# A change to a kernel

A Trainium2 kernel in raw Bass. Each change is traced through the code before it is run; then its result is given, and at the end why.

## The inputs

From the reference program:

~~~python
D_MODEL = 1024
BATCH = 1
SEQ = 1024
DEPTH = 2
HEAD_DIM = 64
Q_HEADS = 8
KV_HEADS = 2
GROUP = Q_HEADS // KV_HEADS
ATTN_WIDTH = Q_HEADS * HEAD_DIM
KV_WIDTH = KV_HEADS * HEAD_DIM
WINDOW = 128
BLOCK = 128
POOL_WIDTH = D_MODEL - ATTN_WIDTH
POOL_WINDOWS = (2, 4, 8, 16)
POOL_GROUPS = len(POOL_WINDOWS)
POOL_GC = POOL_WIDTH // POOL_GROUPS
EVEN_IN = ATTN_WIDTH + 2 * KV_WIDTH + ATTN_WIDTH + POOL_WIDTH + POOL_WIDTH
EVEN_MIX = ATTN_WIDTH + POOL_WIDTH
CONV_WIDTH = D_MODEL
CONV_K = 31
ODD_IN = 3 * CONV_WIDTH
EPS = 1e-6
NEG = -1e30
N_EVEN = (DEPTH + 1) // 2
N_ODD = DEPTH // 2
DEPTH_2 = 1
N_META = 16
D_MIX = D_MODEL
D_ATTN = D_MIX // 2
N_ATTN_HEADS = D_ATTN // HEAD_DIM
D_CONV = D_MIX - D_ATTN
N_CONV_GROUPS = D_CONV // HEAD_DIM
CONV_WIDTH_2 = 3
D_FF = 4 * D_MODEL
Q_BLOCK = 128
EPS_2 = 1e-5
NEG_INF = -1e30
D_IN_PROJ = 3 * D_ATTN + N_ATTN_HEADS + 3 * D_CONV
_drawn_inputs = setup_inputs
def setup_inputs(seed=0):
    out = dict(first_inputs(seed))
    for name, value in second_inputs(seed + 1).items():
        if name != "x":
            out[name + "_2"] = value
    return out
def setup_inputs(seed=0):
    import zlib
    import numpy as np
    out = dict(_drawn_inputs(seed))
    spreads = {}
    factors = {'a_sinks': 3.003,
     'c_ln_b': 3.596,
     'norm_mix_g_2': 3.249,
     'out_norm_g_2': 40.784,
     'norm_mlp_g_2': 12.432,
     'final_norm_g_2': 19.163}
    for name, (base, spread) in spreads.items():
        noise = np.random.default_rng([zlib.crc32(name.encode()), seed]).standard_normal(out[name].shape)
        drawn = base * np.exp(spread * noise) if base else spread * noise
        out[name] = __import__('jax').numpy.asarray(drawn.astype(out[name].dtype))
    for name, factor in factors.items():
        out[name] = (out[name] * factor).astype(out[name].dtype)
    return out
~~~

## The kernel

This version passes the check below. Parts that the changes do not touch are left out, as marked.

~~~python
from contextlib import ExitStack
import concourse.bass as bass
from concourse import mybir
ALU = mybir.AluOpType
ACT = mybir.ActivationFunctionType
AX = mybir.AxisListType
F32 = mybir.dt.float32
F32R = mybir.dt.float32r
BF16 = mybir.dt.bfloat16
I32 = mybir.dt.int32
P = 128
S = 1024
D = 1024
KD = D // P
NB = S // P
HALF = 512
HD = 64
HEADS = 8
GROUP = 4
# ... lines 20 to 25 stand in the diff
WINDOWS = (2, 4, 8, 16)
EPS_A, EPS_B = 1e-6, 1e-5
QK_SCALE = HD ** -0.5
C_IN0 = 0
C_OUT0 = C_IN0 + 18
C_IN1 = C_OUT0 + KD
C_OUT1 = C_IN1 + 3 * KD
C_IN2 = C_OUT1 + KD
C_OUT2 = C_IN2 + 25
C_MLP = C_OUT2 + KD
FG = 4
NG = DF // (FG * P)
C_END = C_MLP + 2 * NG * FG
Q0, K0, V0, U0, GB0, GA0 = 0, 4, 5, 6, 10, 14
USE0 = KD
USE_MLP = USE0 + C_MLP
SP_IN0, SP_OUT0, SP_IN1, SP_OUT1, SP_IN2, SP_MLP = range(6)
G_PRE0, G_POST0, G_PRE1, G_POST1, G_DWB, G_LNG, G_LNB, G_MIX, G_OUTN, G_MLP = range(10)
NGAIN = 10
N_PRE0, N_POST0, N_PRE1, N_LN, N_POST1, N_MIX, N_MLP = range(7)
NORM_EPS = (EPS_A, EPS_A, EPS_A, EPS_A, EPS_A, EPS_B, EPS_B)
class Signal:
# ... lines 48 to 50 left out
    def by(self, ins):
        self.n += 1
        ins.then_inc(self.sem, 1)
        return self.n
def pieces(lo, hi):
    while lo < hi:
        end = min(hi, (lo // HALF + 1) * HALF)
        yield lo, end
        lo = end
def build(nc, x, meta, weights, gains, taps, pool_w, pool_scale, conv_w, b_f, sinks, final_g, out):
    with ExitStack() as ctx:
        top = [-(-nc.sbuf_base // 64) * 64]
        def fixed(name, shape, dt=F32):
            t = nc.alloc_sbuf_tensor_at(name, shape, dt, offset=top[0])
            size = 2 if dt == BF16 else 4
            for n in shape[1:]:
                size *= n
            top[0] += -(-size // 32) * 32
            return t
        def at(name, shape, offset, dt=F32):
            return nc.alloc_sbuf_tensor_at(name, shape, dt, offset=offset)
# ... lines 72 to 85 stand in the diff
        MASKB = fixed("MASKB", [P, P], BF16)
        COLSEL = fixed("COLSEL", [P, 15])
        ROWSEL = fixed("ROWSEL", [8, 8, P])
        GAINS = fixed("GAINS", [P, NGAIN, KD])
        PSCALE = fixed("PSCALE", [P, 4])
        CONVW = fixed("CONVW", [P, 4, 3])
# ... lines 92 to 107 stand in the diff
        SSUM = at("SSUM", [P, S], area + 61440 + 8192)
        P0 = at("P0", [P, 18, S], area)
        PAD = [at(f"PAD{n}", [P, 16 + S], area + 65024 + 4160 * n) for n in range(2)]
        PW = at("PW", [P, 4, P], area + 73728)
        VT0 = at("VT0", [P, NB, P], o_xh)
        BIAS = at("BIAS", [P, HEADS, 2 * P], o_xh + 4096)
        YT0 = at("YT0", [P, 2, GROUP * HD], o_xh + 12288)
        SS0 = at("SS0", [P, 2, GROUP, 2 * P], o_xl)
        PT0 = at("PT0", [P, 2 * GROUP, P], o_xl + 8192)
        G1 = at("G1", [P, KD, TAPS - 1 + S], area)
# ... lines 118 to 124 stand in the diff
        K2 = at("K2", [P, 4, L], area)
        KL2 = at("KL2", [P, 4, L], area, F32R)
        CU = at("CU", [P, 4, L], area + 16640)
        Q2 = at("Q2", [P, 4, S], area + 33280)
        QL2 = at("QL2", [P, 4, S], area + 33280, F32R)
        VF = [at(f"VF{n}", [P, L], area + 49664 + 4160 * n) for n in range(2)]
        T2 = [at(f"T2_{n}", [P, L], area + 49664 + 4160 * n) for n in range(2)]
        CUMH = at("CUMH", [8, L], area + 57984, F32R)
        CUML = at("CUML", [8, L], area + 53824, F32R)
# ... lines 134 to 140 stand in the diff
        KE = [[at(f"KE{r}{e}", [P, LP], o_m[r] + 4608 * e, F32R) for e in range(2)] for r in range(2)]
        QE = [[at(f"QE{r}{e}", [P, S], o_m[r] + 9216 + 4096 * e, F32R) for e in range(2)] for r in range(2)]
        o_s = (o_xh, o_xh + 12800)
        KK = [at(f"KK{e}", [P, LP], o_s[e], F32R) for e in range(2)]
        QQ = [at(f"QQ{e}", [P, S], o_s[e] + 4608, F32R) for e in range(2)]
        QM = [at(f"QM{e}", [P, S], o_s[e] + 8704, F32R) for e in range(2)]
# ... lines 147 to 153 stand in the diff
        CVL = at("CVL", [P, 4, L], area + 16640, F32R)
        XD = nc.dram_tensor("x_kept", (P, KD, S), F32, kind="Internal").ap()
        CUMD = nc.dram_tensor("cum_rows", (HEADS, 2, L), F32, kind="Internal").ap()
        AH = at("AH", [P, 2, FG, S], area, F32R)
        AL = at("AL", [P, 2, FG, S], area + 32768, F32R)
        TM = at("TM", [P, 2, S], area + 65536)
        GFIN = at("GFIN", [P, D], o_xh)
        OT = at("OT", [P, 2, D], o_xh + 4096)
        OSQ = at("OSQ", [P, D], o_xh + 12288)
        PS = ctx.enter_context(nc.psum_tensor("PS", [P, 8 * HALF], F32))
        def slot(n):
            return PS[:, (n % 2) * S:(n % 2 + 1) * S]
        def bank(b, n=1):
            return PS[:, b * HALF:(b + n) * HALF]
# ... lines 168 to 177 left out
        consts = sem("consts")
        psum_full = sem("psum_full")
        evacuated = sem("evacuated")
        x_hi = sem("x_hi")
# ... lines 182 to 270 left out
        I_C, I_B, I_F, I_V, I_K, I_Q = 0, 8, 12, 13, 17, 21
# ... lines 272 to 295 left out
        def _(sp):
# ... lines 297 to 302 left out
            def keep_x():
                sp.wait_ge(x_split, KD * (SP_IN2 + 1))
# ... lines 305 to 313 left out
            def extended(c):
# ... lines 315 to 320 left out
                for e in range(2):
                    own, first = slice(HD * e, HD * (e + 1)), HD * (1 - e)
                    sp.dma_start(KE[r][e][own, 0:L].bitcast(F32), KH2[own, :].bitcast(F32)).then_inc(ext_in[r], 16)
                    sp.dma_start(QE[r][e][own, :].bitcast(F32), QH2[own, :].bitcast(F32)).then_inc(ext_in[r], 16)
                    sp.dma_start(KE[r][e][first:first + 2, 0:L].bitcast(F32), CUMD[2 * c + e]).then_inc(ext_in[r], 16)
            def slots(h):
# ... lines 327 to 333 left out
                sp.dma_start(KK[e][own, 0:L].bitcast(F32), KH2[own, :].bitcast(F32)).then_inc(slot_in[e], 16)
                sp.dma_start(KK[e][other, 0:L].bitcast(F32), KL2[own, c, :].bitcast(F32)).then_inc(slot_in[e], 16)
# ... lines 336 to 349 left out
            for c in range(C_IN2 + 6):
                load(c)
            keep_x()
            for c in range(C_IN2 + 6, C_IN2 + I_F + 6):
                load(c)
            keep_cum()
            for c in range(C_IN2 + I_F + 6, C_OUT2):
# ... lines 357 to 372 left out
            sp.wait_ge(psum_full, USE_MLP + 4 + 12 * (NG - 1))
# ... lines 374 to 380 left out
        def _(pool):
            made = Signal(consts)
            def const(ins):
                pool.wait_ge(made.sem, made.by(ins))
            g = nc.gpsimd
            const(g.memset(IDENT[:], 0.0))
            const(g.affine_select(out=IDENT[:], in_=IDENT[:], compare_op=ALU.not_equal, fill=1.0, base=0,
                                  pattern=[[-1, P]], channel_multiplier=1))
            const(g.memset(COLSEL[:], 0.0))
            const(g.memset(COLSEL[:, 7:8], 1.0))
# ... lines 391 to 396 stand in the diff
            const(g.memset(GROUPS[0:HD, 0:HD], 1.0))
            const(g.memset(GROUPS[HD:P, HD:P], 1.0))
            const(g.tensor_copy(IDENTB[:], IDENT[:]))
            const(g.memset(MASKB[:], 0.0))
            const(g.affine_select(out=MASKB[:], in_=MASKB[:], compare_op=ALU.is_ge, fill=NEG, base=0,
                                  pattern=[[-1, P]], channel_multiplier=1))
            for t in range(16):
                const(g.memset(INVC[:, t:t + 1], 1.0 / (t + 1)))
            const(g.iota(DIST[:], pattern=[[8, 2 * P]], base=-8 * P, channel_multiplier=-8,
                         allow_small_or_imprecise_dtypes=True))
            const(g.affine_select(out=DIST[:], in_=DIST[:], compare_op=ALU.is_ge, fill=NEG, base=P,
                                  pattern=[[-1, 2 * P]], channel_multiplier=1))
            const(g.affine_select(out=DIST[:], in_=DIST[:], compare_op=ALU.is_ge, fill=NEG, base=-1,
                                  pattern=[[1, 2 * P]], channel_multiplier=-1))
            def split(c, u):
# ... lines 412 to 414 left out
                g.tensor_tensor(WL[:, u, :], WRAW[:, u, :], WH[:, u, :].bitcast(F32), ALU.subtract)\
                    .then_inc(w_ready, 1)
            freed = [USE0 + c + 1 for c in range(C_MLP)]
# ... lines 418 to 424 left out
            def init(ins):
                pool.wait_ge(inited.sem, inited.by(ins))
            def ones_and_zeros(t, e):
                first = HD * (1 - e)
                t = t[first:first + HD, :]
# ... lines 430 to 432 left out
            def init_extended(r):
                for e in range(2):
                    first = HD * (1 - e)
                    init(g.memset(KE[r][e][:, L:LP].bitcast(F32), 0.0))
                    init(g.memset(KE[r][e][first:first + HD, :].bitcast(F32), 1.0))
# ... lines 438 to 444 left out
            for c in range(C_END):
                if c >= 2:
                    pool.wait_ge(psum_full, freed[c - 2])
                split(c, c % 2)
                if c == C_IN2 + I_F + 1:
                    pool.wait_ge(x_kept, 32)
                    g.memset(VX[:, :, :, HD:2 * HD], 1.0).then_inc(vx_init, 1)
                    pool.wait_ge(vx_init, 1)
                    for n in range(2):
                        own = slice(HD * n, HD * (n + 1))
                        other = slice(HD * (1 - n), HD * (2 - n))
                        init(g.memset(HN[own, n, :], 1.0 / HD))
                        init(g.memset(HN[other, n, :], EPS_B / HD))
                if c == C_IN2 + I_K + 1:
# ... lines 459 to 461 left out
                if c == C_OUT2:
                    pool.wait_ge(psum_full, USE0 + C_OUT2)
# ... lines 464 to 470 left out
        def _(pe):
            full = Signal(psum_full)
            def transposes_in():
                pe.wait_ge(consts, 2)
                for k in range(KD):
                    if k >= 2:
                        pe.wait_ge(evacuated, k - 1)
                    for b in range(NB):
                        if k == 0:
                            pe.wait_ge(x_in[b], 16)
                        last = nc.tensor.transpose(slot(k)[:, b * P:(b + 1) * P],
                                                   XTOK[:, b, k * P:(k + 1) * P], IDENT[:])
                    full.by(last)
            def three(dst, wh, wl, xh, xl, first, last, cols=None):
                for n, (w, v) in enumerate(((wh, xh), (wh, xl), (wl, xh))):
                    for a, b in cols or ((0, HALF), (HALF, S)):
                        m = nc.tensor.matmul(dst[:, a:b], w, v[:, a:b], start=first and n == 0,
                                             stop=last and n == 2)
                return m
            def chunk(c, i, sp, meta_dst=None):
                u = c % 2
                use = USE0 + c
                n = 0 if i is None else i * 2
                pe.wait_ge(w_ready, n + (c + 1))
                pe.wait_ge(evacuated, n + (use - 1))
                for k in range(KD):
# ... lines 497 to 508 stand in the diff
                    norm(norm_n)
                    c, n = c + 2, n - 2
                with pe.Fori(0, n // 2) as i:
                    for u in range(2):
# ... lines 513 to 522 stand in the diff
                for b in range(NB):
                    m = nc.tensor.matmul(bank(6, 2)[:, b * P:(b + 1) * P], ROWSEL[:, b, :], RR[:],
                                         start=True, stop=True)
                m.then_inc(n_wide, 1)
            def block0():
                pe.wait_ge(evacuated, USE0 + V0 + 1)
# ... lines 529 to 531 left out
                pe.wait_ge(evacuated, USE0 + C_OUT0)
                pe.wait_ge(small_in, 16 * 6)
                for g in range(4):
# ... lines 535 to 537 left out
                    for h in range(2):
                        m = nc.tensor.matmul(slot(g)[:, h * HALF:(h + 1) * HALF], PW[:, g, :],
                                             P0[:, U0 + g, h * HALF:(h + 1) * HALF], start=True, stop=True)
# ... lines 541 to 543 left out
                def scores(t):
                    n, half = divmod(t, 2)
                    r = half * HD
# ... lines 547 to 549 left out
                    for j in range(GROUP):
                        m = nc.tensor.matmul(slot(t)[:, j * 2 * P + k0:(j + 1) * 2 * P],
                                             P0[r:r + HD, Q0 + j, n * P:(n + 1) * P],
                                             P0[r:r + HD, K0, (n - 1) * P + k0:(n + 1) * P],
# ... lines 554 to 634 left out
            def value_turn(n):
                c, g = divmod(n, 3)
                b = 6 + n % 2
                if g == 0:
                    pe.wait_ge(evacuated, USE0 + C_IN2 + I_V + c + 1)
# ... lines 640 to 647 left out
            def scores(n):
                h, half, tiles, width, first, last = unit2(n)
                r, e = (h // 2) % 2, h % 2
                if n == 0:
                    pe.wait_ge(evacuated, USE0 + C_OUT2)
# ... lines 653 to 657 left out
                for j, q0, a, w in tiles:
                    dst = bank((0, 1, 5)[n % 3])[:, a:a + w]
# ... lines 660 to 719 left out
            def out2(n, ks):
# ... lines 721 to 723 left out
                pe.wait_ge(evacuated, use - 1)
# ... lines 725 to 735 left out
                if ks[-1] == ORDER2[-1]:
                    m.then_inc(psum_full, 1)
            def mlp():
                def first_kind(c, use, g, i=None):
                    for j in range(FG):
# ... lines 741 to 745 left out
                        pe.wait_ge(evacuated, n_u + (uu - 1))
# ... lines 747 to 750 left out
                        m.then_inc(psum_full, 1)
                def second_kind(c, use, g, i=None):
                    gp = g % 2
                    for j in range(FG):
# ... lines 755 to 757 left out
                        for e in range(2):
                            uu = use + 2 * j + e
                            pe.wait_ge(evacuated, n_u + (uu - 1))
                            for k in range(FG):
                                pe.wait_ge(a_split, n_g + (FG * g + k + 1))
                                w0 = (e * FG + k) * P
                                m = three(slot(uu), WH[:, cc % 2, w0:w0 + P], WL[:, cc % 2, w0:w0 + P],
                                          AH[:, gp, k, :], AL[:, gp, k, :], k == 0, k == FG - 1)
                            m.then_inc(psum_full, 1)
# ... lines 767 to 778 left out
            def turn_out(use):
                for b in range(NB):
                    pe.wait_ge(evacuated, use)
                    if b >= 2:
                        pe.wait_ge(o_ready, b - 1)
                    for k in range(KD):
                        m = nc.tensor.transpose(slot(use + b)[:, k * P:(k + 1) * P], X[:, k, b * P:(b + 1) * P], IDENT[:])
# ... lines 786 to 793 left out
            norm(N_LN)
            dense(C_OUT1, KD, SP_OUT1)
            norm(N_POST1)
            meta_in2()
            pe.wait_ge(m_split, 1)
# ... lines 799 to 809 stand in the diff
                    for t in range(3):
# ... lines 811 to 820 stand in the diff
                if 1 <= n <= 2:
                    for i in range(4 * n - 4, 4 * n):
                        max_tile(0, i)
            max_turn(0)
            for i in range(NB):
# ... lines 826 to 833 left out
                out2(n, ORDER2)
            turn_out(mlp())
        @block.scalar
        def _(act):
# ... lines 838 to 848 stand in the diff
                if k >= 2:
                    act.wait_ge(sq_added, (KD - 1) * n + max(1, k - 2))
# ... lines 851 to 857 stand in the diff
                hi(SP_IN0, k, X[:, k, :], G_PRE0)
            for k in range(KD):
                square(N_PRE0, k, X[:, k, :])
            norm(N_PRE0)
            for c in range(8):
                act.wait_ge(evacuated, USE0 + GB0 + c + 1)
                g = P0[:, GB0 + c, :]
                nc.scalar.activation(g, g, ACT.Silu).then_inc(gate_done, 1)
            for t in range(UNITS0 + 1):
# ... lines 867 to 875 left out
                if t >= 1:
# ... lines 877 to 879 left out
                    if t <= 2:
                        for j in range(GROUP):
                            ins = nc.scalar.copy(PT0[:, 2 * j + 1, :], bank(4, 2)[:, (2 * j + 1) * P:(2 * j + 2) * P])
                    else:
                        ins = nc.scalar.copy(PT0[:].rearrange("p a b -> p (a b)"), bank(4, 2))
                    ins.then_inc(pt0_copied, 1)
# ... lines 886 to 890 left out
            def post(c, n_norm, sp, gain, between=None):
                for k in range(KD):
                    act.wait_ge(evacuated, USE0 + c + k + 1)
                    square(n_norm, k, Y[:, k, :])
                norm(n_norm)
                if between is not None:
                    between()
                for k in range(KD):
                    act.wait_ge(x_new, KD * (n_norm == N_POST1) + k + 1)
                    hi(sp, k, X[:, k, :], gain)
# ... lines 901 to 904 left out
            for c in range(KD):
                act.wait_ge(evacuated, USE0 + C_IN1 + 3 * c + 2)
                nc.scalar.activation(T1[0][:], T1[0][:], ACT.Sigmoid).then_inc(b_sig, 1)
                act.wait_ge(evacuated, USE0 + C_IN1 + 3 * c + 3)
# ... lines 909 to 913 left out
            for k in range(KD):
                act.wait_ge(cn_ready, k + 1)
                g = G1[:, k, TAPS - 1:]
                nc.scalar.activation(g, g, ACT.Silu, bias=GAINS[:, G_LNB, k:k + 1]).then_inc(cn_silu, 1)
# ... lines 918 to 922 left out
            act.wait_ge(evacuated, USE0 + C_OUT1 + 1)
            act.dma_start(XMT[:], meta).then_inc(meta_in, 16)
            def meta_rms():
                act.wait_ge(meta_in, 16)
                act.wait_ge(astep.sem, astep.by(nc.scalar.activation(XMS[:], XMT[:], ACT.Square,
                                                                    accum_out=SMALL[0:META, 72:73])))
                nc.scalar.activation(SMALL[0:META, 73:74], SMALL[0:META, 72:73], ACT.Sqrt, scale=1.0 / D,
# ... lines 930 to 936 stand in the diff
            for c in range(4):
                if c == 0:
                    act.wait_ge(step_b.sem, 4)
                nc.scalar.activation(Q2[:, c, :], CU[:, c, META:], ACT.Square).then_inc(yc_sq, 1)
            def value_taken(n):
# ... lines 942 to 945 left out
                if g < 2:
                    out = VX[:, 4 * g:4 * g + 4, c, :].rearrange("p a (b d) -> p a b d", b=3)[:, :, 0:3:2, :]
                    src = bank(6 + n % 2).rearrange("p (a b d) -> p a b d", a=4, b=2)
                else:
                    out = VX[0:META, NB, c, :].rearrange("p (b d) -> p b d", b=3)[:, 0:3:2, :]
                    src = bank(6 + n % 2)[0:META, 0:P].rearrange("p (b d) -> p b d", b=2)
                nc.scalar.activation(out, src, ACT.Copy).then_inc(v2_taken, 1)
            for c in range(4):
                act.wait_ge(yc_sum, c + 1)
                nc.scalar.activation(Q2[:, c, :], bank(6, 2), ACT.Sqrt, scale=1.0 / HD,
# ... lines 956 to 959 left out
                if c == 1:
                    act.wait_ge(f_in, 1)
                    z, e = T2[0][0:8, :], T2[1][0:8, :]
                    for f, s, b in ((ACT.Abs, 1.0, 0.0), (ACT.Exp, -1.0, 0.0), (ACT.Ln, 1.0, 1.0)):
                        ins = nc.scalar.activation(e, z if f == ACT.Abs else e, f, scale=s, bias=b)
                        if f == ACT.Ln:
                            ins.then_inc(f_log, 1)
                        else:
                            act.wait_ge(astep.sem, astep.by(ins))
                    act.wait_ge(z_ready, 1)
                    nc.scalar.activation(CUMH[:], z, ACT.Copy).then_inc(cum_hi, 1)
            for n in range(3, 12):
                value_taken(n)
            def keys_queries_hi(c):
# ... lines 974 to 977 left out
                else:
                    act.wait_ge(evacuated, USE0 + C_IN2 + I_K + 1)
                nc.scalar.activation(KH2[:], K2[:, c, :], ACT.Copy).then_inc(kq_hi, 1)
                if c == 0:
                    act.wait_ge(evacuated, USE0 + C_IN2 + I_Q + 1)
                nc.scalar.activation(QH2[:], Q2[:, c, :], ACT.Copy).then_inc(kq_hi, 1)
            def max_hi(h):
# ... lines 985 to 987 left out
                nc.scalar.activation(MXH[:], bank(6)[0:NB, 0:P], ACT.Copy).then_inc(m2_hi, 1)
            def weights_of(n):
# ... lines 990 to 993 left out
                nc.scalar.activation(PT2[n % 3][:, 0:width], bank((0, 1, 5)[n % 3])[:, 0:width], ACT.Exp,
                                     scale=QK_SCALE).then_inc(p2_ready, 1)
# ... lines 996 to 1000 left out
            def roots(c):
                act.wait_ge(hn_kept, 4 * (c + 1))
                nc.scalar.activation(K2[:, c, 0:S], K2[:, c, 0:S], ACT.Sqrt).then_inc(hn_root, 1)
            def heads_hi(c):
                act.wait_ge(y2_ready, c + 1)
                nc.scalar.activation(YH[:, c, 0:S], Q2[:, c, :], ACT.Copy).then_inc(y2_hi, 1)
            def conv_hi(c):
                act.wait_ge(yc_ready, c + 1)
                nc.scalar.activation(CVH[:, c, :], CU[:, c, META:], ACT.Copy).then_inc(cv_hi, 1)
            keys_queries_hi(0)
            act.wait_ge(evacuated, USE0 + C_OUT2)
# ... lines 1012 to 1032 left out
            act.wait_ge(evacuated, USE_MLP)
# ... lines 1034 to 1038 left out
            def hidden(g, use, i=None):
                for j in range(FG):
                    n_c, n_u = (0, 0) if i is None else (i * (2 * FG), i * 24)
                    act.wait_ge(evacuated, n_u + (use + j + 1))
                    nc.scalar.activation(TM[:, j % 2, :], TM[:, j % 2, :], ACT.Square).then_inc(a_sq, 1)
                    act.wait_ge(a_sq, n_c + (FG * g + j + 1))
                    nc.scalar.activation(AH[:, g % 2, j, :], TM[:, j % 2, :], ACT.Copy).then_inc(a_hi, 1)
# ... lines 1046 to 1050 left out
            for b in range(NB):
# ... lines 1052 to 1055 left out
                ins = nc.scalar.activation(OSQ[:], slot(USE_MLP + 3 * NG * FG + b), ACT.Square, accum_out=r)
                act.wait_ge(astep.sem, astep.by(ins))
                nc.scalar.activation(SMALL[:, 78 + b % 2:79 + b % 2], r, ACT.Sqrt, scale=1.0 / D,
                                     bias=EPS[:, 1:2]).then_inc(o_root, 1)
        v = nc.vector
        @block.vector
        def _(dve):
            def then(ins):
# ... lines 1064 to 1074 stand in the diff
                if k == 0:
                    return
                dve.wait_ge(squared, KD * n + k + 1)
                if k >= 2:
                    dve.wait_ge(sq_added, (KD - 1) * n + k - 1)
                v.tensor_tensor(ssum[:], sq[:, 0, :] if k == 1 else ssum[:], sq[:, k % 2, :],
                                ALU.add).then_inc(sq_added, 1)
            def norm(n):
                dve.wait_ge(n_root, n + 1)
                v.reciprocal(RR[:], RT[:]).then_inc(n_inv, 1)
                dve.wait_ge(n_wide, n + 1)
                v.tensor_copy(RB[:], bank(6, 2)).then_inc(n_rb, 1)
                dve.wait_ge(n_rb, n + 1)
            def take(c, dst, op=None):
                use = USE0 + c
                dve.wait_ge(psum_full, use + 1)
                if op is None:
                    v.tensor_tensor(dst, slot(use), RB[:], ALU.mult).then_inc(evacuated, 1)
                else:
                    v.tensor_copy(dst, slot(use)).then_inc(evacuated, 1)
                dve.wait_ge(evacuated, use + 1)
            for k in range(KD):
                dve.wait_ge(psum_full, k + 1)
                v.tensor_copy(X[:, k, :], slot(k)).then_inc(evacuated, 1)
# ... lines 1099 to 1104 left out
            with dve.Fori(0, U0 // 2 + 2) as i:
                for u in range(2):
                    use = USE0 + u
                    dve.wait_ge(psum_full, i * 2 + (use + 1))
                    v.tensor_tensor(P0[:, i * 2 + u, :], slot(use), RB[:], ALU.mult).then_inc(evacuated, 1)
            then(v.memset(PAD[0][:, 0:16], 0.0))
            then(v.memset(PAD[1][:, 0:16], 0.0))
            def windows(g):
                u = P0[:, U0 + g, :]
                then(v.tensor_copy(PAD[0][:, 16:], u))
                a = 0
                for lvl in range(g + 1):
                    sh = 1 << lvl
                    then(v.tensor_tensor(PAD[1 - a][:, 16:], PAD[a][:, 16:], PAD[a][:, 16 - sh:16 + S - sh], ALU.add))
                    a = 1 - a
                w = WINDOWS[g]
                then(v.tensor_tensor(PAD[a][:, 16:16 + w], PAD[a][:, 16:16 + w], INVC[:, 0:w], ALU.mult))
                then(v.tensor_tensor(P0[:, U0 + g, 0:w], PAD[a][:, 16:16 + w], P0[:, U0 + g, 0:w], ALU.subtract))
                v.scalar_tensor_tensor(out=P0[:, U0 + g, w:], in0=PAD[a][:, 16 + w:], scalar=1.0 / w,
# ... lines 1124 to 1130 stand in the diff
                v.tensor_tensor(P0[:, GB0 + c, :], slot(USE0 + GB0 + c), RB[:], ALU.mult).then_inc(evacuated, 1)
            for c in range(4):
                dve.wait_ge(psum_full, USE0 + GA0 + c + 1)
                v.tensor_tensor(P0[:, GA0 + c, :], slot(USE0 + GA0 + c), RB[:], ALU.mult).then_inc(evacuated, 1)
            dve.wait_ge(v0_turned, 1)
            v.tensor_copy(VT0[:].rearrange("p a b -> p (a b)"), bank(6, 2)).then_inc(v0_ready, 1)
            for h in range(HEADS):
                then(v.tensor_scalar(BIAS[:, h, :], DIST[:], 2.0 ** -(h + 1), None, ALU.mult))
            for g in range(4):
# ... lines 1140 to 1142 left out
                v.scalar_tensor_tensor(out=gb, in0=slot(g), scalar=PSCALE[:, g:g + 1], in1=gb, op0=ALU.mult,
                                       op1=ALU.mult).then_inc(pool_taken, 1)
            dve.wait_ge(pool_taken, 4)
            dve.wait_ge(gate_done, 8)
            def maxima0(t):
# ... lines 1148 to 1155 left out
                for j in range(GROUP):
                    ins = v.tensor_tensor_reduce(SS0[:, t % 2, j, k0:], slot(t)[:, j * 2 * P + k0:(j + 1) * 2 * P],
                                                 BIAS[:, half * GROUP + j, k0:], QK_SCALE, -3e38, ALU.add, ALU.max,
                                                 SMALL[:, 48 + j:49 + j])
                then(ins)
                sinks_ = SINKS[:, half * GROUP:(half + 1) * GROUP]
                then(v.tensor_tensor(mx, mx, sinks_, ALU.max))
                then(v.tensor_scalar(SMALL[:, 8 * (t % 2):8 * (t % 2) + 4], mx, -1.0, None, ALU.mult))
                v.tensor_tensor(SMALL[:, 32 + 4 * (t % 4):36 + 4 * (t % 4)], sinks_, mx,
                                ALU.subtract).then_inc(s0_max, 1)
            def output0(t):
# ... lines 1167 to 1177 left out
                for j in range(GROUP):
                    ins = v.tensor_scalar(YT0[:, t % 2, j * HD:(j + 1) * HD], bank(6)[:, j * HD:(j + 1) * HD],
                                          SMALL[:, 56 + j:57 + j], None, ALU.mult)
                ins.then_inc(yt0_ready, 1)
            def gate0(t):
# ... lines 1183 to 1185 left out
                v.tensor_tensor(ga, bank(7)[:, 0:2 * P].rearrange("p (a b) -> p a b", a=2), ga,
                                ALU.mult).then_inc(ya_ready, 1)
# ... lines 1188 to 1198 left out
            def post(c, n_norm, gain_post, sp, gain, between=None):
                for k in range(KD):
                    use = USE0 + c + k
                    dve.wait_ge(psum_full, use + 1)
                    v.tensor_copy(Y[:, k, :], slot(use)).then_inc(evacuated, 1)
# ... lines 1204 to 1223 left out
            def conv(c, first, end):
                acc = bank(6, 2)
                for j in range(first, end):
                    src, tap = G1[:, c, j:j + S], TAPW[:, c, j:j + 1]
# ... lines 1228 to 1235 left out
            for c in range(KD):
                w = C_IN1 + 3 * c
                take(w, G1[:, c, TAPS - 1:])
                if c >= 1:
                    conv(c - 1, 0, TAPS // 3)
                take(w + 1, T1[0][:])
# ... lines 1242 to 1244 left out
                then(v.tensor_tensor(G1[:, c, TAPS - 1:], G1[:, c, TAPS - 1:], T1[0][:], ALU.mult))
                take(w + 2, GATE[:, c, :])
# ... lines 1247 to 1251 left out
            then(v.tensor_scalar(MU[:], bank(4, 2), 1.0 / D, None, ALU.mult))
            for k in range(KD):
                g = G1[:, k, TAPS - 1:]
                v.tensor_tensor(g, g, MU[:], ALU.subtract).then_inc(cf_mid, 1)
# ... lines 1256 to 1260 left out
            for k in range(KD + 2):
                if k < KD:
# ... lines 1263 to 1265 left out
                    v.scalar_tensor_tensor(out=g, in0=g, scalar=GAINS[:, G_LNG, k:k + 1], in1=RB[:], op0=ALU.mult,
                                           op1=ALU.mult).then_inc(cn_ready, 1)
                if 1 <= k <= KD:
                    dve.wait_ge(cn_silu, k)
                    g = G1[:, k - 1, TAPS - 1:]
                    v.tensor_tensor(g, g, GATE[:, k - 1, :], ALU.mult).then_inc(y1_ready, 1)
                if k >= 2:
                    dve.wait_ge(y1_ready, k - 1)
                    lo(SP_OUT1, k - 2, G1[:, k - 2, TAPS - 1:])
            def meta_operand():
                dve.wait_ge(m_root, 1)
                r = SMALL[0:META, 74:75]
                then(v.reciprocal(r, SMALL[0:META, 73:74]))
# ... lines 1279 to 1303 stand in the diff
                for j in (1, 2):
                    then(v.scalar_tensor_tensor(out=t, in0=CU[:, c, META - 2 + j:L - 2 + j], scalar=CONVW[:, c, j:j + 1],
                                                in1=t, op0=ALU.mult, op1=ALU.add))
# ... lines 1307 to 1316 stand in the diff
                then(v.reciprocal(Q2[:, c, :], Q2[:, c, :]))
                v.scalar_tensor_tensor(out=CU[:, c, META:], in0=CU[:, c, META:], scalar=GAINS[:, G_OUTN, 4 + c:5 + c],
                                       in1=Q2[:, c, :], op0=ALU.mult, op1=ALU.mult).then_inc(yc_ready, 1)
                dve.wait_ge(yc_ready, c + 1)
            heads_conv(0)
            dve.wait_ge(f_log, 1)
            z, e = T2[0][0:8, :], T2[1][0:8, :]
            then(v.scalar_tensor_tensor(out=z, in0=z, scalar=0.0, in1=e, op0=ALU.min, op1=ALU.subtract))
            then(v.tensor_tensor_scan(e, z, z, 0.0, ALU.add, ALU.min))
            z_done = v.tensor_scalar(z, e, -1.0 / QK_SCALE, None, ALU.mult)
            z_done.then_inc(z_ready, 1)
            dve.wait_ge(cum_hi, 1)
            v.tensor_tensor(CUML[:], z, CUMH[:].bitcast(F32), ALU.subtract).then_inc(cum_lo, 1)
            for c in range(4):
                w = C_IN2 + I_V + c
                if c == 0:
# ... lines 1333 to 1346 stand in the diff
                dve.wait_ge(kq_hi, 2 * c + 2)
                v.tensor_tensor(QL2[:, c, :], Q2[:, c, :], QH2[:].bitcast(F32), ALU.subtract).then_inc(kq_lo, 1)
            def max_part(h, i):
                dve.wait_ge(m2_full, NB * h + i + 1)
                w = min(META + P * (i + 1), S)
                if i == 0:
                    if h >= 1:
                        dve.wait_ge(m2_turned, h)
                    then(v.tensor_reduce(SMALL[:, 28:29], bank(6)[:, w:w + META], AX.X, ALU.max))
                v.tensor_reduce(SMALL[:, 20 + i:21 + i], bank(6, 2)[:, 0:w], AX.X, ALU.max).then_inc(m2_part, 1)
                if i == NB - 1:
                    dve.wait_ge(m2_part, NB * (h + 1))
                    then(v.tensor_tensor(SMALL[:, 27:28], SMALL[:, 27:28], SMALL[:, 28:29], ALU.max))
                    v.tensor_scalar(SMALL[:, 32:40], SMALL[:, 20:28], -1.0, None, ALU.mult).then_inc(m2_neg, 1)
            def max_lo(h):
# ... lines 1362 to 1364 left out
                v.tensor_tensor(MXL[:], bank(6)[0:NB, 0:P], MXH[:].bitcast(F32), ALU.subtract).then_inc(m2_lo, 1)
            for c in range(4):
                take(C_IN2 + I_Q + c, Q2[:, c, :])
# ... lines 1368 to 1376 left out
            def output2(m):
                h, half = divmod(m, 2)
                c, e = divmod(h, 2)
                own = slice(HD * e, HD * (e + 1))
# ... lines 1381 to 1383 left out
                v.tensor_copy(Q2[own, c, half * HALF:(half + 1) * HALF], bank(2 + m % 2)[own, :]).then_inc(o2_taken, 1)
            def norms(m):
# ... lines 1386 to 1389 left out
                v.tensor_copy(K2[own, c, half * HALF:(half + 1) * HALF], bank(4)[own, :]).then_inc(hn_kept, 1)
            def inverse(c, q):
                dve.wait_ge(hn_root, c + 1)
                s = slice(q * 2 * P, (q + 1) * 2 * P)
                v.reciprocal(K2[:, c, s], K2[:, c, s]).then_inc(hn_inv, 1)
            def scaled(c):
                dve.wait_ge(hn_inv, 4 * (c + 1))
                dve.wait_ge(o2_taken, 4 * (c + 1))
                v.scalar_tensor_tensor(out=Q2[:, c, :], in0=Q2[:, c, :], scalar=GAINS[:, G_OUTN, c:c + 1],
                                       in1=K2[:, c, 0:S], op0=ALU.mult, op1=ALU.mult).then_inc(y2_ready, 1)
            def heads_lo(c):
                dve.wait_ge(y2_hi, c + 1)
                v.tensor_tensor(YL[:, c, :], Q2[:, c, :], YH[:, c, 0:S].bitcast(F32), ALU.subtract).then_inc(y2_split, 1)
            def conv_lo(c):
                dve.wait_ge(cv_hi, c + 1)
                v.tensor_tensor(CVL[:, c, META:], CU[:, c, META:], CVH[:, c, :].bitcast(F32),
                                ALU.subtract).then_inc(cv_split, 1)
# ... lines 1407 to 1435 left out
            for k in range(KD):
                use = USE0 + C_OUT2 + k
                dve.wait_ge(psum_full, use + 1)
                if k == 0:
                    dve.wait_ge(x_back, 32)
                v.tensor_tensor(X[:, k, :], X[:, k, :], slot(use), ALU.add).then_inc(evacuated, 1)
# ... lines 1442 to 1446 left out
            def hidden(g, use, i=None):
                n_c, n_u = (0, 0) if i is None else (i * (2 * FG), i * 24)
                def low(j):
                    dve.wait_ge(a_hi, n_c + (FG * g + j + 1))
                    v.tensor_tensor(AL[:, g % 2, j, :], TM[:, j % 2, :], AH[:, g % 2, j, :].bitcast(F32),
                                    ALU.subtract).then_inc(a_split, 1)
                for j in range(FG):
                    if g > 0 or j >= 2:
                        dve.wait_ge(a_split, n_c + (FG * g + j - 1))
                    dve.wait_ge(psum_full, n_u + (use + j + 1))
                    v.scalar_tensor_tensor(out=TM[:, j % 2, :], in0=slot(use + j), scalar=0.0, in1=RB[:], op0=ALU.max,
                                           op1=ALU.mult).then_inc(evacuated, 1)
# ... lines 1459 to 1461 left out
            def add_out(use, i=None):
                n_u = 0 if i is None else i * 24
                for e in range(KD):
                    dve.wait_ge(psum_full, n_u + (use + e + 1))
                    v.tensor_tensor(X[:, e, :], X[:, e, :], slot(use + e), ALU.add).then_inc(evacuated, 1)
# ... lines 1467 to 1477 left out
            for b in range(NB):
# ... lines 1479 to 1485 left out
                v.scalar_tensor_tensor(out=OT[:, b % 2, :], in0=slot(USE_MLP + 3 * NG * FG + b), scalar=r, in1=GFIN[:],
                                       op0=ALU.mult, op1=ALU.mult).then_inc(o_ready, 1)
# ... lines 1488 to 1540 left out
~~~

## The check

Each version is built for the chip and then run in the instruction-level simulator with its race detector on. The run must end, and the outputs must be finite and agree with the reference within bounds. A version can fail by a data race, a semaphore race, a deadlock, NaN or inf, wrong values, a read of memory that it has not written, or a refusal by the build. The simulator fills memory that was never written with NaN and refuses most reads of bytes that still belong to an earlier tile.

## Change 1, to the kernel above

~~~diff
--- before.py
+++ after.py
@@ -20,6 +20,7 @@
 META = 16
 L = META + S
 LP = 9 * P
+MA = (META + HALF) // 2
 DF = 4 * D
 TAPS = 31
 NEG = -1e30
@@ -72,14 +73,17 @@
         o_x = top[0]
         X = fixed("X", [P, KD, S])
         o_xh = top[0]
-        XH = fixed("XH", [P, KD, S], F32R)
-        o_xl = top[0]
-        XL = fixed("XL", [P, KD, S], F32R)
+        o_xl = o_xh + KD * S * 4
+        XH = at("XH", [P, KD, S], o_xh, F32R)
+        XL = at("XL", [P, KD, S], o_xl, F32R)
+        XHM = fixed("XHM", [P, KD, L], F32R)
+        XLM = fixed("XLM", [P, KD, L], F32R)
         WRAW = fixed("WRAW", [P, 2, D])
         WH = fixed("WH", [P, 2, D], F32R)
         WL = fixed("WL", [P, 2, D], F32R)
-        o_rb = top[0]
-        RB = fixed("RB", [P, S])
+        o_rb = top[0] + 4 * META
+        RBM = fixed("RBM", [P, L])
+        RB = at("RB", [P, S], o_rb)
         IDENT = fixed("IDENT", [P, P])
         GROUPS = fixed("GROUPS", [P, P])
         IDENTB = fixed("IDENTB", [P, P], BF16)
@@ -92,16 +96,13 @@
         BF = fixed("BF", [8, 1])
         SINKS = fixed("SINKS", [P, HEADS])
         EPS = fixed("EPS", [P, 2])
-        o_dist = top[0]
         DIST = fixed("DIST", [P, 2 * P])
-        XMH = at("XMH", [P, KD, META], o_dist, F32R)
-        XML = at("XML", [P, KD, META], o_dist + 512, F32R)
         INVC = fixed("INVC", [P, 16])
         RT = fixed("RT", [8, P])
         RR = fixed("RR", [8, P])
         SMALL = fixed("SMALL", [P, 96])
         area = top[0]
-        assert area + 76416 + 256 <= nc.sbuf_usable_end, (area, nc.sbuf_usable_end)
+        assert area + 75904 <= nc.sbuf_usable_end, (area, nc.sbuf_usable_end)
         XTOK = at("XTOK", [P, NB, D], area)
         Y = at("Y", [P, KD, S], area)
         SQ = at("SQ", [P, 2, S], area + 61440)
@@ -118,7 +119,7 @@
         GATE = at("GATE", [P, KD, S], area + 33728)
         T1 = [at(f"T1_{n}", [P, S], area + 66496 + 4096 * n) for n in range(2)]
         TAPW = at("TAPW", [P, KD, TAPS], area + 74688)
-        ONES = at("ONES", [P, P], area + 75680)
+        ONES = at("ONES", [P, P], o_xh + 65536)
         SQ1 = at("SQ1", [P, 2, S], o_xl + 16384)
         SSUM1 = at("SSUM1", [P, S], o_xl + 24576)
         MU = at("MU", [P, S], o_xl + 28672)
@@ -134,7 +135,7 @@
         KH2 = at("KH2", [P, L], o_x + 27648, F32R)
         QH2 = at("QH2", [P, S], area + 49664, F32R)
         MXH = at("MXH", [8, P], area + 75392, F32R)
-        MXL = at("MXL", [8, P], area + 75904, F32R)
+        MXL = at("MXL", [8, P], o_xh + 66048, F32R)
         XMT = at("XMT", [META, D], area + 40960)
         XMS = at("XMS", [META, D], area + 45056)
         o_m = (area + 57984, o_xh + 25600)
@@ -147,7 +148,7 @@
         VX = at("VX", [P, NB + 1, 4, 3 * HD], o_x)
         SQ2 = [at(f"SQ2_{n}", [P, HALF], o_xh + 43008 + 2048 * n) for n in range(2)]
         PT2 = [at(f"PT2_{n}", [P, HALF], o) for n, o in enumerate((o_xh + 47104, o_rb, o_rb + 2048))]
-        HN = at("HN", [P, 2, HD], area + 76416)
+        HN = at("HN", [P, 2, HD], o_xh + 65536)
         YH = at("YH", [P, 4, L], area, F32R)
         YL = at("YL", [P, 4, S], area + 33280, F32R)
         CVH = at("CVH", [P, 4, S], o_xh + 49152, F32R)
@@ -391,6 +392,7 @@
             const(g.memset(ROWSEL[:], 0.0))
             const(g.affine_select(out=ROWSEL[:], in_=ROWSEL[:], compare_op=ALU.not_equal, fill=1.0, base=0,
                                   pattern=[[-1, 8], [0, P]], channel_multiplier=1))
+            const(g.memset(RBM[:, 0:META], 1.0))
             const(g.memset(EPS[:, 0:1], EPS_A))
             const(g.memset(EPS[:, 1:2], EPS_B))
             const(g.memset(GROUPS[:], 0.0))
@@ -497,12 +499,17 @@
                     pe.wait_ge(x_split, KD * sp + k + 1)
                     w = (WH[:, u, k * P:(k + 1) * P], WL[:, u, k * P:(k + 1) * P])
                     if meta_dst is not None:
-                        three(meta_dst, *w, XMH[:, k, :], XML[:, k, :], k == 0, k == KD - 1, ((0, META),))
-                    m = three(slot(use), *w, XH[:, k, :], XL[:, k, :], k == 0, k == KD - 1)
+                        three(meta_dst, *w, XHM[:, k, 0:MA], XLM[:, k, 0:MA], k == 0, k == KD - 1, ((0, MA),))
+                        m = three(slot(use), *w, XHM[:, k, META:], XLM[:, k, META:], k == 0, k == KD - 1,
+                                  ((MA - META, HALF), (HALF, S)))
+                    elif sp == SP_IN2:
+                        m = three(slot(use), *w, XHM[:, k, META:], XLM[:, k, META:], k == 0, k == KD - 1)
+                    else:
+                        m = three(slot(use), *w, XH[:, k, :], XL[:, k, :], k == 0, k == KD - 1)
                 m.then_inc(psum_full, 1)
             def dense(c, n, sp, meta=False, norm_n=None):
                 def one(c, i):
-                    chunk(c, i, sp, bank(4 + c % 2)[:, 0:META] if meta else None)
+                    chunk(c, i, sp, bank(4 + c % 2)[:, 0:MA] if meta else None)
                 if norm_n is not None:
                     one(c, None)
                     one(c + 1, None)
@@ -513,10 +520,10 @@
                         one(c + u, i)
             def norm(n):
                 src = SSUM1 if n == N_LN else SSUM
-                pe.wait_ge(consts, 6)
+                pe.wait_ge(consts, 7)
                 pe.wait_ge(sq_added, (KD - 1) * (n + 1))
                 for b in range(NB):
-                    m = nc.tensor.matmul(bank(4)[0:8, P:2 * P], COLSEL[:, 7 - b:15 - b], src[:, b * P:(b + 1) * P],
+                    m = nc.tensor.matmul(bank(6)[0:8, 0:P], COLSEL[:, 7 - b:15 - b], src[:, b * P:(b + 1) * P],
                                          start=b == 0, stop=b == NB - 1)
                 m.then_inc(n_sum, 1)
                 pe.wait_ge(n_inv, n + 1)
@@ -799,11 +806,11 @@
             dense(C_IN2 + I_C, 8, SP_IN2, meta=True, norm_n=N_MIX)
             dense(C_IN2 + I_B, 4, SP_IN2)
             heads_conv(0)
-            chunk(C_IN2 + I_F, None, SP_IN2, bank(4 + I_F % 2)[:, 0:META])
+            chunk(C_IN2 + I_F, None, SP_IN2, bank(4 + I_F % 2)[:, 0:MA])
             heads_conv(1)
             for n in range(4):
                 c = C_IN2 + I_V + n
-                chunk(c, None, SP_IN2, bank(4 + c % 2)[:, 0:META])
+                chunk(c, None, SP_IN2, bank(4 + c % 2)[:, 0:MA])
                 if n == 0:
                     heads_conv(2)
                 else:
@@ -811,10 +818,10 @@
                         value_turn(3 * (n - 1) + t)
                 if n == 1:
                     heads_conv(3)
-            chunk(C_IN2 + I_K, None, SP_IN2, bank(4 + (C_IN2 + I_K) % 2)[:, 0:META])
+            chunk(C_IN2 + I_K, None, SP_IN2, bank(4 + (C_IN2 + I_K) % 2)[:, 0:MA])
             for t in range(9, 12):
                 value_turn(t)
-            chunk(C_IN2 + I_K + 1, None, SP_IN2, bank(4 + (C_IN2 + I_K + 1) % 2)[:, 0:META])
+            chunk(C_IN2 + I_K + 1, None, SP_IN2, bank(4 + (C_IN2 + I_K + 1) % 2)[:, 0:MA])
             dense(C_IN2 + I_K + 2, 2, SP_IN2, meta=True)
             for n in range(4):
                 chunk(C_IN2 + I_Q + n, None, SP_IN2)
@@ -838,11 +845,12 @@
             for t, src in ((GAINS, gains), (PSCALE, pool_scale), (CONVW, conv_w), (BF, b_f),
                            (SINKS, sinks), (PW, pool_w)):
                 act.dma_start(t[:], src).then_inc(small_in, 16)
-            act.wait_ge(consts, 8)
+            act.wait_ge(consts, 9)
             act.wait_ge(small_in, 16 * 6)
             def hi(sp, k, src, gain=None):
                 scale = 1.0 if gain is None else GAINS[:, gain, k:k + 1]
-                nc.scalar.activation(XH[:, k, :], src, ACT.Copy, scale=scale).then_inc(x_hi, 1)
+                dst = XHM[:, k, META:] if sp == SP_IN2 else XH[:, k, :]
+                nc.scalar.activation(dst, src, ACT.Copy, scale=scale).then_inc(x_hi, 1)
             def square(n, k, src, sq=SQ):
                 if k == 0 and n > 0:
                     act.wait_ge(sq_added, (KD - 1) * n)
@@ -851,7 +859,7 @@
                 nc.scalar.activation(sq[:, k % 2, :], src, ACT.Square).then_inc(squared, 1)
             def norm(n):
                 act.wait_ge(n_sum, n + 1)
-                nc.scalar.activation(RT[:], bank(4)[0:8, P:2 * P], ACT.Sqrt, scale=1.0 / D,
+                nc.scalar.activation(RT[:], bank(6)[0:8, 0:P], ACT.Sqrt, scale=1.0 / D,
                                      bias=EPS[0:8, 0:1] if NORM_EPS[n] == EPS_A else EPS[0:8, 1:2]).then_inc(n_root, 1)
             for k in range(KD):
                 act.wait_ge(evacuated, k + 1)
@@ -930,7 +938,7 @@
                                      bias=EPS[0:META, 1:2]).then_inc(m_root, 1)
                 act.wait_ge(m_turned, 1)
                 for k in range(KD):
-                    ins = nc.scalar.activation(XMH[:, k, :], bank(5)[:, k * META:(k + 1) * META], ACT.Copy,
+                    ins = nc.scalar.activation(XHM[:, k, 0:META], bank(5)[:, k * META:(k + 1) * META], ACT.Copy,
                                                scale=GAINS[:, G_MIX, k:k + 1])
                 ins.then_inc(m_hi, 1)
             post(C_OUT1, N_POST1, SP_IN2, G_MIX, meta_rms)
@@ -1064,11 +1072,13 @@
                 dve.wait_ge(step.sem, step.by(ins))
             def lo(sp, k, src, gain=None):
                 dve.wait_ge(x_hi, KD * sp + k + 1)
-                h = XH[:, k, :].bitcast(F32)
+                h, l = XH[:, k, :].bitcast(F32), XL[:, k, :]
+                if sp == SP_IN2:
+                    h, l = XHM[:, k, META:].bitcast(F32), XLM[:, k, META:]
                 if gain is None:
-                    ins = v.tensor_tensor(XL[:, k, :], src, h, ALU.subtract)
+                    ins = v.tensor_tensor(l, src, h, ALU.subtract)
                 else:
-                    ins = v.scalar_tensor_tensor(out=XL[:, k, :], in0=src, scalar=GAINS[:, gain, k:k + 1], in1=h,
+                    ins = v.scalar_tensor_tensor(out=l, in0=src, scalar=GAINS[:, gain, k:k + 1], in1=h,
                                                  op0=ALU.mult, op1=ALU.subtract)
                 ins.then_inc(x_split, 1)
             def add_square(n, k, sq=SQ, ssum=SSUM):
@@ -1124,7 +1134,7 @@
                                        in1=P0[:, U0 + g, w:], op0=ALU.mult, op1=ALU.subtract).then_inc(pooled, 1)
                 dve.wait_ge(pooled, g + 1)
             dve.wait_ge(evacuated, USE0 + GB0)
-            dve.wait_ge(consts, 33)
+            dve.wait_ge(consts, 34)
             for c in range(4):
                 windows(c)
                 dve.wait_ge(psum_full, USE0 + GB0 + c + 1)
@@ -1279,25 +1289,23 @@
                 v.tensor_scalar(XMS[:], XMT[:], r, None, ALU.mult).then_inc(m_scaled, 1)
                 dve.wait_ge(m_hi, 1)
                 for k in range(KD):
-                    ins = v.scalar_tensor_tensor(out=XML[:, k, :], in0=bank(5)[:, k * META:(k + 1) * META],
-                                                 scalar=GAINS[:, G_MIX, k:k + 1], in1=XMH[:, k, :].bitcast(F32),
+                    ins = v.scalar_tensor_tensor(out=XLM[:, k, 0:META], in0=bank(5)[:, k * META:(k + 1) * META],
+                                                 scalar=GAINS[:, G_MIX, k:k + 1], in1=XHM[:, k, 0:META].bitcast(F32),
                                                  op0=ALU.mult, op1=ALU.subtract)
                 ins.then_inc(m_split, 1)
             post(C_OUT1, N_POST1, G_POST1, SP_IN2, G_MIX, meta_operand)
-            def take_meta(c, dst, factor=None, rows=P):
-                src = bank(4 + c % 2)[0:rows, 0:META]
-                dve.wait_ge(psum_full, USE0 + c + 1)
-                if factor is None:
-                    then(v.tensor_copy(dst, src))
-                else:
-                    then(v.tensor_tensor(dst, src, factor, ALU.mult))
+            def take_long(c, dst, rows=P):
+                use = USE0 + c
+                dve.wait_ge(psum_full, use + 1)
+                then(v.tensor_tensor(dst[:, 0:MA], bank(4 + c % 2)[0:rows, 0:MA], RBM[0:rows, 0:MA], ALU.mult))
+                v.tensor_tensor(dst[:, MA:], slot(use)[0:rows, MA - META:], RBM[0:rows, MA:],
+                                ALU.mult).then_inc(evacuated, 1)
+                dve.wait_ge(evacuated, use + 1)
             for c in range(4):
                 w = C_IN2 + I_C + 2 * c
-                take_meta(w, T2[0][:, 0:META])
-                take(w, T2[0][:, META:])
-                take_meta(w + 1, CU[:, c, 0:META], T2[0][:, 0:META])
-                take(w + 1, CU[:, c, META:])
-                then(v.tensor_tensor(CU[:, c, META:], CU[:, c, META:], T2[0][:, META:], ALU.mult))
+                take_long(w, T2[0][:])
+                take_long(w + 1, CU[:, c, :])
+                then(v.tensor_tensor(CU[:, c, :], CU[:, c, :], T2[0][:], ALU.mult))
             for c in range(4):
                 t, b = T2[0][:, 0:S], T2[1][:, 0:S]
                 then(v.tensor_scalar(t, CU[:, c, META - 2:L - 2], CONVW[:, c, 0:1], None, ALU.mult))
@@ -1307,10 +1315,7 @@
                 take(C_IN2 + I_B + c, b)
                 dve.wait_ge(step_b.sem, step_b.by(v.tensor_tensor(CU[:, c, META:], t, b, ALU.mult)))
             w = C_IN2 + I_F
-            take_meta(w, T2[0][0:8, 0:META], rows=8)
-            dve.wait_ge(psum_full, USE0 + w + 1)
-            v.tensor_tensor(T2[0][0:8, META:], slot(USE0 + w)[0:8, :], RB[0:8, :], ALU.mult).then_inc(evacuated, 1)
-            dve.wait_ge(evacuated, USE0 + w + 1)
+            take_long(w, T2[0][0:8, :], 8)
             v.tensor_scalar(T2[0][0:8, :], T2[0][0:8, :], BF[:], None, ALU.add).then_inc(f_in, 1)
             def heads_conv(c):
                 dve.wait_ge(yc_root, c + 1)
@@ -1333,14 +1338,12 @@
                     dve.wait_ge(cum_kept, 32)
                 elif c >= 2:
                     dve.wait_ge(v2_turned, 3 * (c - 1))
-                take_meta(w, VF[c % 2][:, 0:META])
-                take(w, VF[c % 2][:, META:])
+                take_long(w, VF[c % 2][:])
                 if c < 3:
                     heads_conv(c + 1)
             for c in range(4):
                 w = C_IN2 + I_K + c
-                take_meta(w, K2[:, c, 0:META])
-                take(w, K2[:, c, META:])
+                take_long(w, K2[:, c, :])
             def keys_queries_lo(c):
                 dve.wait_ge(kq_hi, 2 * c + 1)
                 v.tensor_tensor(KL2[:, c, :], K2[:, c, :], KH2[:].bitcast(F32), ALU.subtract).then_inc(kq_lo, 1)
~~~

### Trace

1. The diff, hunk by hunk.
- Sizes: adds `MA = 264`.
- Layout: `XHM`, `XLM` are `[P, KD, L]`; `XH`, `XL` become aliases over the same bytes. `RBM` holds `L` columns and `RB` is its tail at `o_rb`.
- `XMH`, `XML` go; the assert falls to `area + 75904`.
- `ONES` moves to `o_xh + 65536`, `MXL` to `o_xh + 66048`, `HN` to `o_xh + 65536`.
- Pool: one more const, `RBM[:, 0:META]`; `consts` thresholds rise to 7, 9, 34.
- PE: meta columns grow from 16 to 264 in bank 4 or 5; the slot gets pieces (248,512) and (512,1024); SP_IN2 reads `XHM`/`XLM`.
- Norm sums move from bank 4 to bank 6, in PE and ACT.
- ACT and DVE: `hi`, `lo`, `meta_rms` and `meta_operand` write `XHM`/`XLM`.
- DVE: `take_long` replaces `take_meta` plus `take` in C, V and K, and `take_meta` plus a written-out wait and `v.tensor_tensor` in F.

2. Space. Fixed buffers in bytes: X 32768, XHM and XLM 33280 each, three weight buffers 24576, RBM 4160: 128064. IDENT 512, GROUPS 512, IDENTB 256, MASKB 256, COLSEL 64, ROWSEL 4096, GAINS 320, PSCALE 32, CONVW 64, BF 32, SINKS 32, EPS 32, DIST 1024, INVC 64, RT 512, RR 512, SMALL 384: 8704. So area is base + 136768, and area + 75904 is base + 212672. The Trainium skill's SBUF page gives about 208 KiB usable, 212992, which leaves 320 bytes for the base. The base is not printed, so a refusal cannot be excluded but nothing printed shows one. The highest printed area tenant, `MXH`, ends at 75392 + 512 = 75904, which fits the assert.

3. Constants. The new memset comes before both EPS memsets. `norm` in PE went 6 to 7; ACT needs the second EPS memset, 8 to 9; DVE needs the later INVC and DIST group, 33 to 34. Each shift equals the one added increment. `RBM[:, 0:16]` sits below `o_rb`, and `PT2` starts at `o_rb`, so the ones survive until use. Closed.

4. Split columns. The long row has 1040 columns: 0:264 come from `XHM[:, k, 0:MA]`, and slot columns 248:1024 come from `XHM[:, k, META:]`, which is long columns 264:1040. `take_long` reads bank columns 0:264 into `dst[:, 0:264]`, and `slot(use)[0:rows, 248:]` into `dst[:, 264:]`, 776 columns on both sides. The unwritten slot columns 0:248 are not read by it. Each matmul piece stays in one bank. Only the second op raises `evacuated`, and the first is awaited through `then`, so chunk c + 2 (`evacuated` at least use - 1) finds bank 4 + c%2 taken. Closed.

5. Bank 6 for the norm sum. Does the sum collide with the broadcast into `bank(6, 2)`? PE writes the sum, ACT reads it before `n_root`, DVE follows with `n_inv`, and PE waits `n_inv` before the ROWSEL matmuls. That chain orders them. The previous norm's `RB` copy raises `n_rb`, which DVE itself waits before later work. The old spot, bank 4 columns 128:256, would now lie inside the 264 meta columns for `norm_n=N_MIX`, so the move is required. Some neighbouring bank 6 users are left out; no collision shows.

6. Aliasing `XHM`/`XLM` over `XH`/`XL`. `XHM` row k starts at o_xh + 4160k; `XLM` spans o_xh + 33280 to 66560. Could `hi(SP_IN2)` overwrite an `XH` operand still used by C_OUT1? `post` first waits `evacuated` through `USE0 + c + k + 1` for all eight k, so every C_OUT1 matmul has finished. `meta_rms` runs as `between`, after that loop. `lo` follows `x_hi`. Closed. DVE writes the meta part of `XLM` before `m_split`, which PE awaits before the dense call.

7. The three relocated buffers share the tail of `XLM`. Row 7 spans 33280 + 7·4160 = 62400 to 66560. `ONES` and `HN` cover 65536 to 66048, row 7 columns (65536 - 62400)/4 = 784 to 911. `MXL` covers columns 912 to 1039 on partitions 0 to 7. `XL` itself ended at 65536, so the overlap concerns only `XLM`.

8. `ONES`: its use precedes SP_IN2, since `MU` is formed from the column sums in the layer-norm phase, before `lo(SP_IN2)`. Its writer is left out. No conflict is seen.

9. `MXL`: is it written while PE still reads `XLM` row 7? `max_lo` follows `max_turn(0)`, which PE issues after the Q loop with its last chunk. The Trainium skill's tensor engine page says matmuls complete in program order, so a result of `max_turn(0)` implies all SP_IN2 matmuls are done. Closed, as far as the left-out waits of `max_lo` show.

10. `HN`: who writes it and when? Pool, in the chunk loop:
`if c == C_IN2 + I_F + 1:` then `pool.wait_ge(x_kept, 32)`, the VX memset, and `init(g.memset(HN[own, n, :], 1.0 / HD))` with `init(g.memset(HN[other, n, :], EPS_B / HD))`. I_F is 12, so this is after `split` of relative chunk 13, the first V chunk. All 128 partitions and both n are written, 512 bytes each.
Does PE still need `XLM` row 7 then? SP_IN2 runs relative chunks 0 to 24: V 13 to 16, K 17 to 20, Q 21 to 24. Each ends with k = 7 and reads `XLM[:, k, META:]`, columns 248 on or all, so long columns 784 to 911 are included every time.

11. Which wait could hold the memset behind those reads? `x_kept` comes from `keep_x`, which waits `x_split` of SP_IN2: operands made, not consumed. `vx_init` is Pool's own. `pool.wait_ge(psum_full, freed[c - 2])`, with the printed base `freed` of USE0 + c + 1, waits for relative chunk 11 at c = 13; lines 418 to 424 are left out. Even a stricter entry cannot wait for chunk 14 or later, whose weights Pool has not yet split.
Chunk 13: PE needs `w_ready`, raised by `split(13)` before the memset, and `evacuated`. Nothing makes PE wait for `inited` before it, nor Pool for PE's chunk 13 read. So the Pool write and the PE read of the same bytes are unordered: a data race.
Chunks 14 to 24 need a later `split`, which Pool issues after `init` waits, so they would read 1/64 or 1e-5/64 in place of the low parts for those tokens. The low part of k = 7 is lost there, so values would also drift.

12. Previously `HN` lay at `area + 76416`, outside the operands, so this timing was harmless; the diff moves the address and leaves the memset where it was. No later line rewrites `XLM`.

13. Weighing. The unordered Pool memset of `HN` against PE's reads of `XLM` row 7 in chunk 13 exists on every schedule, as no semaphore joins them. The clobbered values in V, K and Q come later. The 320-byte margin is possible trouble only. The forecast is a data race on the bytes at o_xh + 65536.

Verdict before the run: it fails with a data race (chance of passing: 4 in 100).

### Result

The version read memory that it had not written, or went out of bounds.

~~~text
RuntimeError: Attempt to read data for sbuf tensor RBM_57 (id: 14) accessed memory that's potentially conflicting with
  - RB_58 (line 72, 
~~~

## Trying a fix

The message, cut after `RB_58 (line 72,`, refuses a read through `RBM` of bytes that belong to `RB`; 57, 58 and 14 name the tensors, and 72 is given for RB. The change allocates `RB = at("RB", [P, S], o_rb)` over RBM's tail. `norm` writes `RB[:]`, which takes those bytes over; then `take_long` reads `RBM[0:rows, 0:MA]`, whose columns 16 to 263 are RB's. Writes and reads must go through one tensor, while many lines use `RB`, so `RB` should become a slice of `RBM`. `XHM` and `XLM` are written and read under their own names. The early stop hides steps 10 and 11: Pool's `HN` memset overwrites XLM row 7. `HN` takes DIST's bytes, freed by removing `XMH` and `XML`.

~~~diff
--- before.py
+++ after.py
@@ -84,5 +84,5 @@
         o_rb = top[0] + 4 * META
         RBM = fixed("RBM", [P, L])
-        RB = at("RB", [P, S], o_rb)
+        RB = RBM[:, META:]
         IDENT = fixed("IDENT", [P, P])
         GROUPS = fixed("GROUPS", [P, P])
@@ -97,4 +97,5 @@
         SINKS = fixed("SINKS", [P, HEADS])
         EPS = fixed("EPS", [P, 2])
+        o_dist = top[0]
         DIST = fixed("DIST", [P, 2 * P])
         INVC = fixed("INVC", [P, 16])
@@ -149,5 +150,5 @@
         SQ2 = [at(f"SQ2_{n}", [P, HALF], o_xh + 43008 + 2048 * n) for n in range(2)]
         PT2 = [at(f"PT2_{n}", [P, HALF], o) for n, o in enumerate((o_xh + 47104, o_rb, o_rb + 2048))]
-        HN = at("HN", [P, 2, HD], o_xh + 65536)
+        HN = at("HN", [P, 2, HD], o_dist)
         YH = at("YH", [P, 4, L], area, F32R)
         YL = at("YL", [P, 4, S], area + 33280, F32R)
~~~

One tensor now owns all 1040 columns, and `o_rb` stays where `PT2` expects it. `HN` needs 512 of DIST's 1024 bytes; the last printed read of `DIST` builds `BIAS`, long before `x_kept`. No semaphore count and no space total changes. Left-out uses of `RB` must accept a slice, as `[:]` should. `ONES` and `MXL` still share XLM's tail and rest on left-out waits, as do some bank 6 users. Passing looks likely, with those as the remaining risks. Chance of passing: 77 in 100.

The patched version passed the check.

The pass bears out the slice, which quiets a refusal about names: the program does the same with `RB` as before. The `HN` hunk does change the program, removing an overlap with `XLM`; neither hunk was tested alone, nor the patched version run on a chip. Nothing of the change is given up. `MXL` still shares XLM's row 7 behind left-out waits.

## Why change 1 failed

The rule is in the stated check: most reads of bytes that still belong to another tile are refused, and the message shows that it goes by tensor. Before the change, the meta columns took no factor from `RB`, and `norm` wrote and `take` read the rest under that one name. The wait `dve.wait_ge(n_rb, n + 1)` already orders copy before read. By the code, this fault harms only the checker's run, not a chip.

The trace in hindsight. Step 4 closed too early. Its column counts are right, but it did not ask under which name the factor `RBM[0:rows, 0:MA]` was last written. Step 3 stopped at "the ones survive until use", which covers only columns 0 to 15. The printed `v.tensor_copy(RB[:], bank(6, 2))` beside the two separate allocations would have shown it. Step 6 examined aliasing only for `XHM` and `XLM`, although step 1 had listed `RB` as the tail of `RBM`.

Step 13 ranked the `HN` fault first. Its reasoning in steps 10 and 11 fits the printed lines: Pool's memset overwrites part of `XLM` row 7 while V, K and Q chunks still need it. But V comes after the C chunks, whose `take_long` already stops the run. That fault was not run to. The patched version does not have it: `HN` lies at `o_dist`, on bytes whose last printed use is building `BIAS`. The byte sums of step 2 hold.

To carry over. When a change lays a second tensor over an existing one, check for every read which name last wrote each of its bytes; a correct address and a correct wait do not satisfy this checker, while a slice of one tensor does.
